# A change to a kernel

A Trainium2 kernel in raw Bass. Each change is traced through the code before it is run; then its result is given, and at the end why.

## The inputs

From the reference program:

~~~python
D_MODEL = 1024
BATCH = 1
SEQ = 512
DEPTH = 2
CHUNK = 64
N_MIXERS = 2
N_SSD_LAYERS = (DEPTH + 1) // 2
N_SWA_LAYERS = DEPTH // 2
EPS = 1e-6
D_FF = 4 * D_MODEL
SSD_HEAD_DIM = 64
SSD_INNER = (3 * D_MODEL) // 2
SSD_HEADS = SSD_INNER // SSD_HEAD_DIM
SSD_GROUPS = 4
SSD_STATE = 128
SSD_CONV = 4
SSD_GN = SSD_GROUPS * SSD_STATE
SSD_CONV_DIM = SSD_INNER + 2 * SSD_GN
SSD_IN = SSD_INNER + SSD_CONV_DIM + SSD_HEADS
SWA_HEAD_DIM = 64
SWA_Q_HEADS = D_MODEL // SWA_HEAD_DIM
SWA_KV_HEADS = 4
SWA_WINDOW = 128
SWA_WINDOW_CHUNKS = SWA_WINDOW // CHUNK
SWA_Q_WIDTH = SWA_Q_HEADS * SWA_HEAD_DIM
SWA_KV_WIDTH = SWA_KV_HEADS * SWA_HEAD_DIM
SWA_IN = SWA_Q_WIDTH + 2 * SWA_KV_WIDTH
MEM_TOKENS = 256
MEM_HEADS = 4
MEM_HEAD_DIM = 128
MEM_WIDTH = MEM_HEADS * MEM_HEAD_DIM
REL_BUCKETS = 32
REL_MAX_DIST = 128
kernel_name = "hybrid_ssd_swa_sink_memxattn_trunk"
~~~

The reference program's inputs, by name, type and shape:

~~~text
x: float32 [1, 512, 1024]
mem: float32 [1, 256, 1024]
ssd_w_in: float32 [1, 1024, 4632]
ssd_conv_w: float32 [1, 4, 2560]
ssd_conv_b: float32 [1, 2560]
ssd_dt_bias: float32 [1, 24]
ssd_A_log: float32 [1, 24]
ssd_D: float32 [1, 24]
ssd_gate_norm: float32 [1, 1536]
ssd_w_out: float32 [1, 2048, 1024]
swa_w_in: float32 [1, 1024, 2048]
swa_sinks: float32 [1, 16]
swa_w_out: float32 [1, 1536, 1024]
rel_bias: float32 [32, 16]
mem_norm: float32 [2, 1024]
w_mem_kv: float32 [2, 1024, 1024]
norm_mix_pre: float32 [2, 1024]
norm_mix_post: float32 [2, 1024]
norm_mlp_pre: float32 [2, 1024]
norm_mlp_post: float32 [2, 1024]
w_up: float32 [2, 1024, 4096]
w_down: float32 [2, 4096, 1024]
~~~

## The kernel

This version passes the check below. Parts that the changes do not touch are left out, as marked.

~~~python
import math
from contextlib import ExitStack
import numpy as np
import concourse.bass as bass
from concourse import mybir
F32 = mybir.dt.float32
F32R = mybir.dt.float32r
ALU = mybir.AluOpType
ACT = mybir.ActivationFunctionType
AX = mybir.AxisListType
P = 128
T, D, FF, M = 512, 1024, 4096, 256
KT, NT, MT = D // P, T // P, M // P
# ... lines 14 to 33 left out
PROD, UP, DOWN = 7, 13, 14
PAIRS, STEPS = 3, 14
# ... lines 36 to 78 left out
M5, M2, M3, M1, M4, M7, M6 = range(PROD)
# ... lines 80 to 88 left out
WEIGHT_SUM = {M2: (0, (5, 11)), M1: (2, (8, 14)), M7: (1, (6, 12)), M6: (3, (10, 16))}
# ... lines 90 to 97 left out
C11, C22, C12, C21 = range(4)
# ... lines 99 to 125 left out
def build(nc, a, out):
    ctx = ExitStack()
    with ctx:
# ... lines 129 to 133 left out
        at = [base]
# ... lines 135 to 151 left out
        after = put("after", [P, P])
# ... lines 153 to 161 left out
        stat = put("stat", [P, 8, 16])
# ... lines 163 to 218 left out
        g_post = put("g_post", [P, D], F32, 8)
# ... lines 220 to 237 left out
        w_sum = put("w_sum", [P, 2, 512], F32, 0)
        o1 = put("o1", [P, 2, 512], F32, 16)
        e_sum = put("e_sum", [P, 2, 512], F32, 20)
        junk1 = put("junk1", [P, D], F32, 24)
# ... lines 242 to 281 left out
        def up_left(r):
# ... lines 283 to 285 left out
            at = (slice(None), slice(4 * kh, 4 * kh + 4), slice(256 * th, 256 * th + 256))
# ... lines 287 to 296 left out
        def halves(t):
            return (o1[:, t, :], o0[:, t, :]) if t < 2 else (o0[:, t, :], e_sum[:, t - 2, :])
# ... lines 299 to 304 left out
        G = [ctx.enter_context(nc.psum_tensor(f"G{i}", [P, 512], F32)) for i in range(4)]
        X = [ctx.enter_context(nc.psum_tensor(f"X{i}", [P, 512], F32)) for i in range(4)]
# ... lines 307 to 316 left out
        BANKS = {M5: (G[0], G[1]), M2: (G[2], G[3]), M3: (G[0], G[1]), M1: (X[0], X[1]), M4: (G[2], G[3]),
# ... lines 318 to 336 left out
        ss0_done, bias0_done, og_done, ss1_done, root_done = (
            sem(n) for n in ("ss0_done", "bias0_done", "og_done", "ss1_done", "root_done"))
        og1_done, h_half, h_done, hs_done, hroot_done = (
            sem(n) for n in ("og1_done", "h_half", "h_done", "hs_done", "hroot_done"))
# ... lines 341 to 366 left out
        prod_tile0 = sem("prod_tile0")
        m5_kept, w_done, c12_kept, e_done, e_full, c21_kept, w_full, late_done = (
            sem(n) for n in ("m5_kept", "w_done", "c12_kept", "e_done", "e_full", "c21_kept", "w_full", "late_done"))
# ... lines 370 to 372 left out
        p_copied, c_made, up_relu = sem("p_copied"), sem("c_made"), sem("up_relu")
# ... lines 374 to 377 left out
        o_sent = sem("o_sent")
        skew = nc.dram_tensor("bias_rows", (QH, CH * REL), F32, kind="Internal").ap()
        cs_rows = nc.dram_tensor("cs_rows", (UNITS, SR * P), F32, kind="Internal").ap()
        tsum = [nc.dram_tensor(f"tsum{i}", (4, FF // 2, 512), F32, kind="Internal").ap() for i in range(2)]
        def product_ready(eng, i, r, t):
            if t == 0:
                eng.wait_ge(prod_tile0, PROD * i + r + 1)
            else:
                eng.wait_ge(panel_done, P_DOWN[i] + 8 * r + 8)
# ... lines 387 to 393 left out
        def _(sp):
            def load(src, blk, q):
                p = 4 * blk + q
                if p < 4 * B_W0 + 2:
                    sp.wait_ge(lo_done, p - 3)
                    if p == 4 * B_MEM + 6:
                        sp.wait_ge(panel_done, 4 * B_Q0 + 4)
                else:
                    sp.wait_ge(lo_done, p - 1)
                sp.dma_start(raw_of(blk, q)[:, :, :], src).then_inc(
# ... lines 404 to 408 left out
            def load_group(g, q):
                if g > 0:
                    sp.wait_ge(lo_done, 4 * B_GRP[g] + q - 3)
                place = raw_of(B_GRP[g], q)
                sp.dma_start(place[:, :, 0:384], cols(SI + 384 * g, 384)[q]).then_inc(raw_in[q], 16)
                sp.dma_start(place[:, :, 384:512], cols(2 * SI + P * g, P)[q]).then_inc(raw_in[q], 16)
            def load_rows(v):
                c = v % NT
                if v == 0:
                    sp.wait_ge(cs_out, 16)
                if v >= 3:
                    sp.wait_ge(s_y, v - 2)
# ... lines 421 to 429 left out
            for t in range(NT):
                sp.dma_start(x_tok[:, t, :], x_of_tile[t]).then_inc(x_in[t], 16)
            for q in range(2):
                load_group(0, q)
            for t in range(MT):
                sp.dma_start(mem_tok[t][:, :], a["mem"][0][P * t:P * t + P, :]).then_inc(mem_in, 16)
# ... lines 436 to 451 left out
            def gains(post, pre, i_post, i_pre):
                sp.dma_start(g_post[:, :], a[post][i_post:i_post + 1, :].to_broadcast([P, D])).then_inc(g_post_in, 16)
                if pre is not None:
                    sp.dma_start(g_pre[:, :], a[pre][i_pre:i_pre + 1, :].to_broadcast([P, D])).then_inc(g_pre_in, 16)
            v = view(a["ssd_w_out"][0], 0, 2)
            x_rows = a["x"][0].rearrange("(t p) d -> t p d", p=P)
            for j in range(2):
                for q in range(8):
                    load(v[q, j], B_W0 + 2 * j + q // 4, q % 4)
                    if (j, q) == (0, 7):
                        sp.wait_ge(y_tr, 12)
                        gains("norm_mix_post", "norm_mlp_pre", 0, 0)
                    elif (j, q) == (1, 3):
                        sp.wait_ge(ma_o, MH)
                        for t in range(NT):
                            sp.dma_start(h[:, t, :], x_rows[t]).then_inc(h_in, 16)
            def right(i, r, q):
                rows = slice(256 * q, 256 * q + 256)
                if r in WEIGHT_SUM:
                    src = tsum[i][WEIGHT_SUM[r][0]][rows, :]
                else:
                    f, j = {M5: (0, 1), M3: (1, 1), M4: (1, 0)}[r]
                    src = a["w_down"][i][2048 * f:2048 * f + 2048, 512 * j:512 * j + 512][rows, :]
                return src.rearrange("(k p) n -> p k n", p=P)
            def mlp(i, blk):
# ... lines 477 to 480 left out
                def block_panel(role, g, q):
                    kh, j = int(role[0]) - 1, 2 + 2 * g + int(role[1]) - 1
                    x = raw_place(role, g, q)
                    sp.dma_start(up_raw[x][:, :, :], up[2 * kh + q, j]).then_inc(ring_in[x % 4], 16)
                for g in range(PAIRS):
                    first = 4 * blk + up_panel(g - 1, 0)
                    if g == 0:
                        sp.wait_ge(panel_done, 4 * blk)
                    for q in range(2):
                        if g > 0:
                            sp.wait_ge(up_sum, 24 * i + 8 * (g - 1) + SUM_IN[P4] + q + 1)
                        block_panel("11", g, q)
                    for role, r in (("12", P7), ("22", P3), ("21", P4)):
                        for q in range(2):
                            if g > 0:
                                sp.wait_ge(lo_done, first + 2 * r + q + 1)
                            elif q == 0 and role != "21":
                                sp.wait_ge(lo_done, 4 * blk + (7 if role == "12" else 8))
                            block_panel(role, g, q)
                for r in range(PROD):
                    if r in WEIGHT_SUM:
                        for x in range(4):
                            sp.wait_ge(sum_in[x], 16 * WEIGHT_SUM[r][1][i])
                    for q in range(8):
                        n = 8 * r + q
                        if n < 4:
                            if n == 2:
                                sp.wait_ge(up_sum, 24 * i + 8 * (PAIRS - 1) + SUM_IN[P4] + 1)
                            else:
                                sp.wait_ge(lo_done, 4 * blk + up_panel(PAIRS - 1, 2 * (P7, P3, P2, P4)[n]) + 1)
                        else:
                            sp.wait_ge(lo_done, P_DOWN[i] + n - 3)
                        if n == 20:
                            sp.wait_ge(panel_done, P_DOWN[i] + 16)
                            sp.wait_ge(h_done, 8 * i + 4)
                            sp.wait_ge(u_tok_done, 8 * i + 4)
# ... lines 517 to 520 left out
                        sp.dma_start(down_raw[n % 4][:, :, :], right(i, r, q)).then_inc(ring_in[n % 4], 16)
            mlp(0, B_F0)
            v = view(a["swa_w_in"][0], QH * CH, 1)
            for q in range(4):
                sp.wait_ge(lo_done, 4 * B_KV + q - 3)
                sp.dma_start(down_raw[q][:, :, :], v[q, 0]).then_inc(ring_in[q], 16)
# ... lines 527 to 531 left out
            for n in range(12):
                load(v[n % 6, n // 6], B_W1 + n // 4, n % 4)
                if n == 7:
                    sp.wait_ge(a_o, NCH)
                    gains("norm_mix_post", "norm_mlp_pre", 1, 1)
            mlp(1, B_F1)
            o = out[0].rearrange("(t p) d -> t p d", p=P)
# ... lines 539 to 547 stand in the diff
            ps.memset(upper[:, :], 1.0).then_inc(pool_step, 1)
            ps.memset(after[:, :], 1.0).then_inc(pool_step, 1)
            ps.wait_ge(pool_step, 3)
            ps.affine_select(out=ident[:, :], in_=ident[:, :], compare_op=ALU.not_equal, fill=1.0,
                             base=0, pattern=[[-1, P]], channel_multiplier=1).then_inc(consts, 1)
# ... lines 553 to 558 left out
            def skip_diagonal(g):
                gh = slice(SR * g, SR * g + SR)
                ps.tensor_tensor(DI[:, :, :], ident[:, :].unsqueeze(1).to_broadcast([P, SR, P]),
                                 bcast[:, 2, gh].unsqueeze(2).to_broadcast([P, SR, P]),
                                 ALU.mult).then_inc(s_di, 1)
            def weight_copy(i, x, r, done):
                rows = slice(512 * r, 512 * r + 512)
                src = a["w_down"][i][0:2048, 0:512] if x < 2 else tsum[i][0 if x == 2 else 2]
                if done:
                    ps.wait_ge(sum_in[r], 16 * done)
                ps.dma_start(tsum[i][x][rows, :], src[rows, :]).then_inc(sum_in[r], 16)
            def weight_add(i, x, f, j, r, done):
                rows = slice(512 * r, 512 * r + 512)
                src = a["w_down"][i][2048 * f:2048 * f + 2048, 512 * j:512 * j + 512][rows, :]
                ps.wait_ge(sum_in[r], 16 * done)
                ps.dma_start(tsum[i][x][rows, :], src, accum_op=ALU.add).then_inc(sum_in[r], 16)
# ... lines 575 to 597 left out
            for v in range(UNITS):
                g, c = divmod(v, NT)
                gh = slice(SR * g, SR * g + SR)
# ... lines 601 to 617 left out
                if c < NT - 1:
# ... lines 619 to 622 left out
                    ps.tensor_tensor(Xdec[n % 2][:, :, :], xtok[v % 2][:, 0:384].rearrange("p (h d) -> p h d", d=HD),
                                     aftdt[:, c, gh].unsqueeze(2).to_broadcast([P, SR, HD]),
                                     ALU.mult).then_inc(s_xdec, 1)
                if 0 < c < NT - 1:
                    ps.wait_ge(s_state, sts(v - 1))
                    ps.wait_ge(s_off, offs(v))
                    ps.tensor_tensor(state[:, :, :], state[:, :, :],
                                     tot[:, c, gh].unsqueeze(2).to_broadcast([P, SR, HD]),
                                     ALU.mult).then_inc(s_decayed, 1)
# ... lines 632 to 636 left out
        def _(act):
# ... lines 638 to 640 left out
            def hi(blk, q):
                if isinstance(blk, int) and 4 * blk + q >= N_PANELS:
                    return
                src = raw_of(blk, q)
# ... lines 645 to 653 left out
                if isinstance(blk, int) and B_MEM <= blk < B_W0:
                    for k in range(2):
                        gain = g_mem[(blk - B_MEM) // 2][:, 2 * q + k:2 * q + k + 1]
                        part = act.activation(whi[q][:, k, :], src[:, k, :], ACT.Copy, scale=gain)
                    part.then_inc(hi_done, 1)
                    return
                act.activation(whi[q][:, :, :], src[:, :, :], ACT.Copy).then_inc(hi_done, 1)
# ... lines 661 to 663 left out
            def token_rms(t, src, junk):
                act.activation(junk, src, ACT.Square, accum_out=tok_rms[:, 0, t:t + 1]).then_inc(tok_sq, 1)
# ... lines 666 to 668 left out
            def u0_hi(k):
                act.wait_ge(tr_ready, k + 1)
                bank = (G + X)[k]
# ... lines 672 to 914 left out
            def first_squares(m, src):
                for t in range(NT):
# ... lines 917 to 919 left out
                        act.wait_ge(ss0_done, 4 * m + t)
                    act.activation((junk1 if m % 2 else junk)[:, 0:512], src(t), ACT.Square,
                                   accum_out=stat[:, 0, 4 * m + t:4 * m + t + 1]).then_inc(ss0_done, 1)
            def norm_out(m, t):
                c = 4 * m + t
# ... lines 925 to 933 stand in the diff
                               accum_out=stat[:, 2, c:c + 1]).then_inc(ss1_done, 1)
                act.wait_ge(ss1_done, c + 1)
                act.wait_ge(bias0_done, m + 1)
                act.activation(stat[:, 3, c:c + 1], stat[:, 2, c:c + 1], ACT.Sqrt, bias=stat[:, 1, c:c + 1],
                               scale=1.0 / D).then_inc(root_done, 1)
            def norm_in(m, t):
                c = 4 * m + t
                act.wait_ge(h_done, c + 1)
                act.activation((junk1 if m % 2 else junk)[:, :], h[:, t, :], ACT.Square,
                               accum_out=stat[:, 5, c:c + 1]).then_inc(hs_done, 1)
                act.wait_ge(hs_done, c + 1)
                act.activation(stat[:, 6, c:c + 1], stat[:, 5, c:c + 1], ACT.Sqrt, bias=eps[:, 0:1],
# ... lines 946 to 952 left out
            def u_copy(i, t):
                act.wait_ge(uhi_ready, U0[2 * i + 2] + 2 * t + 2)
                act.wait_ge(ulo_ready, U0[2 * i + 2] + 2 * t + 2)
                for x in range(2):
                    at = slice(P * t + 64 * x, P * t + 64 * x + 64)
                    cp = act.activation(u_raw[i][:, :, 0:4, at],
# ... lines 959 to 1004 left out
            def mlp(i, f0, blk):
# ... lines 1006 to 1028 left out
                def relu_out(g, c, src):
                    place = up_out(g, c)
                    for t in range(2):
                        at = slice(512 * t, 512 * t + 512)
                        done = act.activation(place[:, at], place[:, at] if src is None else src[t][:, :], ACT.Relu)
                    done.then_inc(up_relu, 1)
                def square_out(g, c):
                    act.wait_ge(up_relu, 12 * i + 4 * g + c + 1)
# ... lines 1037 to 1040 left out
                def up_step(g, k):
# ... lines 1042 to 1059 left out
                    elif k == 2 * P6:
                        up_after(g, 2 * P5 + 1)
                        if g > 0:
                            act.wait_ge(c_made, 2 * (PAIRS * i + g))
# ... lines 1064 to 1073 left out
                    elif k == 2 * P3 + 1:
                        act.wait_ge(c_made, 2 * (PAIRS * i + g) + 2)
# ... lines 1076 to 1085 left out
                def right_hi(n):
                    act.wait_ge(ring_in[n % 4], 16 * (RING_TURNS * i + 2 * PAIRS + n // 4 + 1))
                    act.wait_ge(panel_done, P_DOWN[i] + n - 3)
                    act.activation(whi[n % 4][:, :, :], down_raw[n % 4][:, :, :], ACT.Copy).then_inc(hi_done, 1)
                def left_parts(r, c):
                    if r in SUM_OF:
                        act.wait_ge(left_sum, 16 * i + 4 * SUM_RANK[SUM_OF[r]] + c + 1)
                    else:
                        act.wait_ge(hidsq_done, 24 * i + (16 if r < M3 else 24))
                    if r == M5 and c < 2:
                        act.wait_ge(panel_done, 4 * blk + up_panel(PAIRS - 1, 2 * (P5, P6)[c] + 1) + 1)
# ... lines 1097 to 1118 left out
                for r in range(PROD):
                    for q in range(8):
# ... lines 1121 to 1128 left out
                        if (r, q) == (M2, 0):
                            for t in range(2):
                                product_ready(act, i, M5, t)
                                act.activation(w_sum[:, t, :], BANKS[M5][t][:, :], ACT.Copy).then_inc(m5_kept, 1)
                        elif (r, q) == (M1, 0):
                            for t in range(2):
                                product_ready(act, i, M3, t)
                                act.activation(o1[:, t, :], BANKS[M3][t][:, :], ACT.Copy).then_inc(c12_kept, 1)
                        elif (r, q) == (M7, 0):
                            for t in range(2):
                                product_ready(act, i, M4, t)
                                act.activation(o0[:, 2 + t, :], BANKS[M4][t][:, :], ACT.Copy).then_inc(c21_kept, 1)
# ... lines 1141 to 1244 left out
        def _(dve):
# ... lines 1246 to 1250 left out
            def lo(blk, q):
# ... lines 1252 to 1254 left out
                if isinstance(blk, int) and B_MEM <= blk < B_W0:
                    for k in range(2):
                        gain = g_mem[(blk - B_MEM) // 2][:, 2 * q + k:2 * q + k + 1]
                        part = dve.scalar_tensor_tensor(out=wlo[q][:, k, :], in0=raw_of(blk, q)[:, k, :], scalar=gain,
# ... lines 1259 to 1262 left out
                src = raw_of(blk, q)
# ... lines 1264 to 1268 left out
            def token_norm(t, src, dst):
                dve.wait_ge(tok_root, t + 1)
                link(dve.reciprocal(tok_rms[:, 2, t:t + 1], tok_rms[:, 1, t:t + 1]))
                dve.tensor_scalar(dst, src, tok_rms[:, 2, t:t + 1], None, ALU.mult).then_inc(tok_norm, 1)
            def u0_lo(k):
                dve.wait_ge(uhi_ready, k + 1)
                bank = (G + X)[k]
# ... lines 1276 to 1289 left out
            dve.tensor_scalar(par[:, 92:192], X[2][:, 3 * P:3 * P + 100], 0.5, None, ALU.mult).then_inc(par_done, 1)
            dve.wait_ge(tok_root, NT)
            link(dve.reciprocal(tok_rms[:, 2, NT - 1:NT], tok_rms[:, 1, NT - 1:NT]))
            dve.tensor_scalar(xn[:, NT - 1, 0:P], ident[:, :], tok_rms[:, 2, NT - 1:NT], None,
                              ALU.mult).then_inc(tok_norm, 1)
# ... lines 1295 to 1341 left out
            def maxima(i, B, n):
# ... lines 1343 to 1346 left out
                dve.tensor_scalar(msum[:, 1, j:j + 2], msum[:, 0, j:j + 2], -1.0, None, ALU.mult).then_inc(ma_neg, 1)
# ... lines 1348 to 1354 left out
            def memory_step(i, mp, yh, yl, B, n, next_panel):
# ... lines 1356 to 1361 left out
                dve.tensor_tensor(mp[tp][:, :, :], mp[tp][:, :, :],
                                  msum[:, 3, j:j + 2].unsqueeze(2).to_broadcast([P, 2, M]), ALU.mult).then_inc(ma_p, 1)
# ... lines 1364 to 1369 left out
            def z_out(j, banks):
                for b in banks:
                    dve.wait_ge(z_tanh, 4 * j + b + 1)
                    dve.scalar_tensor_tensor(out=sz[:, b, j, :], in0=tanh[b % 2][:, :], scalar=1.0,
                                             in1=G[b][:, :], op0=ALU.add, op1=ALU.mult).then_inc(bank_free[b], 1)
            def convolve_pair(o, b0, n):
                for b in (b0, b0 + 1):
                    dve.wait_ge(bank_free[b], n + 1)
                for x, w in enumerate((2, 1, 0)):
                    for b in (b0, b0 + 1):
# ... lines 1380 to 1383 left out
                        dve.scalar_tensor_tensor(out=c, in0=xconv[o][:, b, 0:T - (TAPS - 1 - w)],
                                                 scalar=conv_w[:, w, ch:ch + 1], in1=c, op0=ALU.mult,
                                                 op1=ALU.add).then_inc(conv_ready if w == 0 else conv_step, 1)
            def silu_pair(o, b0):
                for b in (b0, b0 + 1):
                    dve.wait_ge(x_tanh, 4 * o + b + 1)
                    dve.scalar_tensor_tensor(out=xconv[o][:, b, :], in0=tanh[b % 2][:, :], scalar=1.0,
                                             in1=conv[b][:, :], op0=ALU.add, op1=ALU.mult).then_inc(xbc_done, 1)
            def unit_masked(v):
# ... lines 1393 to 1395 left out
                dve.tensor_tensor(CBm[:, :], X[2][:, 384:512], upper[:, :], ALU.mult).then_inc(s_cbm, 1)
            def unit_within(v):
# ... lines 1398 to 1409 left out
                dve.tensor_tensor(csrow[v % 3][:, :, :], csrow[v % 3][:, :, :], Kseg[:, :, :],
                                  ALU.mult).then_inc(s_m, 1)
            def unit_state(v):
# ... lines 1413 to 1421 left out
                else:
                    dve.wait_ge(s_decayed, decs(v))
                    dve.tensor_tensor(state[:, :, :], new, state[:, :, :], ALU.add).then_inc(s_state, 1)
            def unit_gate(v):
# ... lines 1426 to 1435 left out
                dve.scalar_tensor_tensor(out=zv, in0=y, scalar=0.5, in1=zv, op0=ALU.mult,
                                         op1=ALU.mult).then_inc(s_gated, 1)
            def gate_scale(g, n=0):
# ... lines 1439 to 1442 left out
                for c in range(NT):
                    v = NT * g + c
                    zv = sz_t[:, c, 384 * g:384 * g + 384]
                    dve.tensor_scalar(zv, zv, gsum[:, 1, v:v + 1], None, ALU.mult).then_inc(gate_done, 1)
# ... lines 1447 to 1451 left out
            def first_steps(blk, q):
                if (blk, q) == (0, 1):
                    dve.wait_ge(dthi_done, 1)
                    dve.tensor_tensor(dtlo, dtw[:, :, :], dthi.bitcast(F32), ALU.subtract).then_inc(dtlo_done, 1)
                    dve.tensor_tensor(pair[:, :], ident[0:2 * SH, 0:SH], ident[0:2 * SH, SH:2 * SH],
                                      ALU.add).then_inc(dtlo_done, 1)
                elif (blk, q) == (1, 0):
                    softplus()
                elif (blk, q) == (1, 3):
                    dve.wait_ge(cs_exp, 1)
                    dve.tensor_tensor(row(R_AFTDT), row(R_AFT), row(R_DT), ALU.mult).then_inc(aftdt_done, 1)
# ... lines 1463 to 1531 left out
                if q == 6:
                    memory_lo(0, ymhi0, ymlo0, BM, MH - 1)
            def first_bias(m):
                dve.wait_ge(ss0_done, 4 * m + 4)
                dve.tensor_scalar(stat[:, 1, 4 * m:4 * m + 4], stat[:, 0, 4 * m:4 * m + 4], 1.0 / D, EPS,
# ... lines 1537 to 1546 stand in the diff
                    dve.wait_ge(h_done, c - 1)
                dve.tensor_tensor(og[t % 2][:, :], X[t][:, :], g_post[:, 512:1024], ALU.mult).then_inc(og1_done, 1)
            def add_out(m, t):
                c = 4 * m + t
                dve.wait_ge(root_done, c + 1)
                link(dve.reciprocal(stat[:, 4, c:c + 1], stat[:, 3, c:c + 1]))
                if m % 2 == 0:
                    dve.wait_ge(bank_free[t], F_DOWN[m] + 1)
                    lower, upper_half = o0[:, t, :], og[t % 2][:, :]
                else:
                    dve.wait_ge(og_done, 4 * (m // 2) + t + 1)
                    lower, upper_half = (halves(t)[1], halves(t)[0]) if t < 2 else halves(t)
                if m == 0:
                    dve.wait_ge(h_in, 16 * NT)
                if m % 2 and t < 2:
                    dve.wait_ge(og1_done, c + 1)
# ... lines 1563 to 1570 stand in the diff
                link(dve.reciprocal(stat[:, 7, c:c + 1], stat[:, 6, c:c + 1]))
                dve.wait_ge(u_tr, c)
                dve.wait_ge(g_pre_in, 16 * (m + 1))
                dve.wait_ge(h_done, c + 1)
                dve.scalar_tensor_tensor(out=u_tok[:, :], in0=h[:, t, :], scalar=stat[:, 7, c:c + 1], in1=g_pre[:, :],
                                         op0=ALU.mult, op1=ALU.mult).then_inc(u_tok_done, 1)
            def u_lo(m, t):
                for x in range(2):
                    at = (slice(None), slice(None), slice(P * t + 64 * x, P * t + 64 * x + 64))
                    dve.wait_ge(uhi_ready, U0[m + 2] + 2 * t + x + 1)
# ... lines 1581 to 1590 stand in the diff
                    add_out(m, 0)
                    scaled(m, 0)
                    gained(m, 1)
                    add_out(m, 1)
# ... lines 1595 to 1601 stand in the diff
                    u_lo(m, 0)
                lo(nb, 0)
# ... lines 1604 to 1610 stand in the diff
                    lo(nb, 2)
                    add_out(m, 3)
                    lo(nb, 3)
                    scaled(m, 3)
                else:
# ... lines 1616 to 1624 left out
            def out_proj(blk, pan, m, nb):
# ... lines 1626 to 1631 left out
                for t in range(NT):
                    dve.wait_ge(ss0_done, 4 * m + t + 1)
                    dve.tensor_tensor(o0[:, t, :], G[t][:, :], g_post[:, 0:512], ALU.mult).then_inc(bank_free[t], 1)
# ... lines 1635 to 1638 left out
            def mlp(i, f0, blk):
                m = 2 * i + 1
                def half_relu(x, b):
                    bank = (G[2 + b // 2] if x else X[b // 2])[:, 256 * (b % 2):256 * (b % 2) + 256]
                    dve.tensor_scalar(hid[:, x, 0, b, :], bank, 0.0, None,
# ... lines 1644 to 1648 left out
                def s_add(n):
                    u = u_raw[i]
                    a11, a12, a21, a22 = (u[:, kh, 0:4, t] for t in (slice(0, 256), slice(256, 512)) for kh in range(2))
                    s1, s2, s4, s3 = (s_raw[i][y][:, :, :] for y in range(4))
                    out_at, x, y, op = ((s1, a21, a22, ALU.add), (s2, s1, a11, ALU.subtract),
# ... lines 1654 to 1678 left out
                def up_step(g, k):
                    if k == 2 * P2:
                        up_after(g, 2 * P6 + 1)
                        dve.wait_ge(p_copied, 2 * (PAIRS * i + g) + 2)
# ... lines 1683 to 1754 left out
                for g in range(PAIRS):
                    for k in range(STEPS):
                        up_step(g, k)
                for r in range(PROD):
                    for q in range(8):
                        if r == M6 and q < 2:
                            late_half(i, q)
# ... lines 1762 to 1767 left out
                        if (r, q) == (M3, 0):
                            for t in range(2):
                                product_ready(dve, i, M2, t)
                                dve.wait_ge(m5_kept, 2 * i + t + 1)
                                dve.tensor_tensor(w_sum[:, t, :], BANKS[M2][t][:, :], w_sum[:, t, :],
                                                  ALU.add).then_inc(w_done, 1)
                        elif (r, q) == (M1, 0):
                            for t in range(2):
                                dve.wait_ge(c12_kept, 2 * i + t + 1)
                                dve.wait_ge(w_done, 2 * i + t + 1)
                                dve.tensor_tensor(e_sum[:, t, :], BANKS[M3][t][:, :], w_sum[:, t, :],
                                                  ALU.subtract).then_inc(e_done, 1)
                        elif (r, q) == (M4, 0):
# ... lines 1781 to 1787 stand in the diff
                                dve.wait_ge(c21_kept, 2 * i + t + 1)
                                dve.wait_ge(w_done, 2 * i + t + 1)
                                dve.tensor_tensor(w_sum[:, t, :], BANKS[M4][t][:, :], w_sum[:, t, :],
                                                  ALU.subtract).then_inc(w_full, 1)
                        elif (r, q) == (M7, 2):
                            dve.wait_ge(g_post_in, 16 * (m + 1))
                            for t in range(NT):
                                dve.wait_ge(ss0_done, 4 * m + t + 1)
                                first = halves(t)[0]
                                dve.tensor_tensor(first, first, g_post[:, 512:1024] if t < 2 else g_post[:, 0:512],
                                                  ALU.mult).then_inc(og_done, 1)
                            first_bias(m)
                        elif (r, q) in ((M6, 1), (M6, 2)):
# ... lines 1801 to 1807 left out
            def keys(x, b, src, sem_):
                dve.tensor_copy(kT[:, b, 256 * x:256 * x + 256], src[:, 256 * b:256 * b + 256]).then_inc(sem_, 1)
# ... lines 1810 to 1816 left out
            def queries(n, blk, j, b):
                group_ready(dve, n, 4 * blk + 4, b)
                kv = slice(CH * (b // 2), CH * (b // 2) + CH)
                for s in range(2):
                    half = slice(CH * s, CH * s + CH)
# ... lines 1822 to 1828 left out
            for s in range(2):
                half = slice(CH * s, CH * s + CH)
                link(dve.tensor_copy(sinkb[half, 0, :], sink_row[half, :].rearrange("p (r s) -> p r s", s=2)[:, :, s]))
            link(dve.tensor_scalar(sinkb[:, 1, :], sinkb[:, 0, :], -1.0, None, ALU.mult))
            part_lo(1, "K")
            dve.wait_ge(bias_in, 32)
            def w_lo(j):
                hf, t = divmod(j, NCH // 2)
                where = (slice(None), slice(4 * hf, 4 * hf + 4), slice(P * t, P * t + P))
# ... lines 1838 to 1840 left out
            def w_biased(u):
# ... lines 1842 to 1846 left out
                for g in range(2):
                    s = X[g][:, 256 * (u % 2):256 * (u % 2) + 256].rearrange("p (r n) -> p r n", r=2)
                    biased = dve.scalar_tensor_tensor(out=sc[u % 2][:, 2 * g:2 * g + 2, 0:w], in0=s[:, :, 0:w],
                                                      scalar=float(CH) ** -0.5,
                                                      in1=bias[:, 4 * hf + 2 * g:4 * hf + 2 * g + 2, P - w:P],
                                                      op0=ALU.mult, op1=ALU.add)
                biased.then_inc(a_sb, 1)
            def w_maxima(u):
                hf, c = divmod(u, NCH)
                w = P if c > 0 else CH
                cols, heads = slice(4 * u, 4 * u + 4), slice(4 * hf, 4 * hf + 4)
                dve.wait_ge(a_sb, u + 1)
                link(dve.tensor_reduce(satt[:, 0, cols], sc[u % 2][:, :, 0:w], AX.X, ALU.max))
                link(dve.scalar_tensor_tensor(out=satt[:, 1, cols], in0=satt[:, 0, cols], scalar=-1.0,
                                              in1=sinkb[:, 1, heads], op0=ALU.mult, op1=ALU.min))
                dve.tensor_tensor(satt[:, 4, cols], satt[:, 1, cols], sinkb[:, 0, heads], ALU.add).then_inc(a_neg, 1)
            def w_norm(u):
                w = P if u % NCH else CH
                cols = slice(4 * u, 4 * u + 4)
                dve.wait_ge(a_exp, 5 * u + 5)
                link(dve.tensor_tensor(satt[:, 5, cols], satt[:, 2, cols], satt[:, 3, cols], ALU.add))
                link(dve.reciprocal(satt[:, 5, cols], satt[:, 5, cols]))
                dve.tensor_tensor(sc[u % 2][:, :, 0:w], sc[u % 2][:, :, 0:w],
                                  satt[:, 5, cols].unsqueeze(2).to_broadcast([P, 4, w]), ALU.mult).then_inc(a_p, 1)
# ... lines 1871 to 1906 left out
                if todo is not None:
                    ahead(*todo)
            for blk in (B_QB, B_Q1):
                for q in range(4):
                    attention_panel(blk, q)
# ... lines 1912 to 1918 stand in the diff
        def _(pe):
            def gemm(n, blk, panels, form, x_wait, free, q0=0, total=None, after_bank=None, go_on=False,
                     first=False):
                total = total or panels
                for q in range(panels):
# ... lines 1924 to 1929 left out
                    for b in range(4):
                        if q == 0:
                            free(b)
                        for k in range(2):
# ... lines 1934 to 1939 left out
                            for x, (o, st, mv, fresh) in enumerate(todo):
                                if first and (q, b, k, x) == (0, 0, 1, 2):
                                    pe.wait_ge(lo_done, 1)
                                mm = pe.matmul(o, st, mv, start=(kt == 0 and fresh and not go_on),
# ... lines 1944 to 1950 left out
            def bank(f):
                return lambda b: pe.wait_ge(bank_free[b], f)
            def last_panels(n, blk, total, form, x_wait, q0, after):
                for t in range(NT):
                    for x, q in enumerate(range(total - 4, total)):
# ... lines 1956 to 1960 left out
                        for k in range(2):
                            for o, st, mv, fresh in form(t, s, k, 2 * q + k):
# ... lines 1963 to 1969 left out
            def turn_u(m, t, f):
# ... lines 1971 to 1980 left out
                elif t == 1:
                    pe.wait_ge(c21_kept, m + 1)
                    pe.wait_ge(w_full, m + 1)
                elif t == 2:
                    pe.wait_ge(ulo_ready, U0[m + 2] + 2)
                    if m % 2 == 0:
                        pe.wait_ge(u_raw_done, 2 * m + 1)
# ... lines 1988 to 1994 stand in the diff
                        tr = pe.transpose(U_BANK[t][x][:, 64 * k:64 * k + 64], u_tok[half, P * k:P * k + P],
                                          ident[half, half])
                tr.then_inc(u_tr, 1)
            def turn_behind(m, f):
# ... lines 1999 to 2004 left out
            def split(m, n, blk, form, f):
                for half in range(2):
                    for q in range(4):
                        if half == 0:
                            pe.wait_ge(lo_done, 4 * blk + q + 1)
                        if q == 0:
                            pe.wait_ge(ulo_ready, U0[m + 2] + 4 * half + 4)
                            if m % 2 == half:
                                pe.wait_ge(og1_done, 4 * m + 2)
                            elif m % 2 == 0:
                                pe.wait_ge(u_raw_done, 2 * m + 2)
                        for b in range(4):
                            for k in range(2):
                                for o, st, mv, fresh in form(half, b, q, k, 2 * q + k):
                                    mm = pe.matmul(o, st, mv, start=(q == 0 and k == 0 and fresh),
# ... lines 2020 to 2034 left out
            def half_still(half, b, s, k, kt, o=None):
                o = half_bank(half, b) if o is None else o
                cols, toks = slice(P * b, P * b + P), slice(256 * half, 256 * half + 256)
# ... lines 2038 to 2040 left out
            def half_keys_values(half, b, s, k, kt):
# ... lines 2042 to 2044 left out
                rows = slice(P * (2 * half + b - 2), P * (2 * half + b - 2) + P)
# ... lines 2046 to 2048 left out
            def tokens_still(x_of, banks):
                def form(b, s, k, kt):
                    xh, xl = x_of(kt, slice(P * b, P * b + P))
# ... lines 2052 to 2265 left out
            for blk in range(B_W0):
# ... lines 2267 to 2273 left out
                free = bank(blk) if blk > 0 else lambda b: pe.wait_ge(ulo_ready, b + 1)
# ... lines 2275 to 2305 left out
            gemm(N_W0, B_W0, 8, tokens_still(y0_of, G), y0_wait, bank(F_W0), after_bank=y0_behind)
# ... lines 2307 to 2311 left out
            def mlp(i, f0, blk):
# ... lines 2313 to 2319 left out
                def up_product(g, r):
                    hi_u, lo_u = up_left(r)
                    for q in range(2):
# ... lines 2323 to 2325 left out
                        for y in range(4):
                            o = UP_BANKS[r][y // 2][:, 256 * (y % 2):256 * (y % 2) + 256]
                            cols = slice(P * y, P * y + P)
                            for k in range(2):
                                kt, fresh = 2 * q + k, r in (P1, P5) and (q, y % 2, k) == (0, 0, 0)
                                pe.matmul(o, whi[s][:, k, cols], hi_u[:, kt, :], start=fresh, stop=False,
# ... lines 2332 to 2337 left out
                for g in range(PAIRS):
# ... lines 2339 to 2341 left out
                    else:
                        pe.wait_ge(up_relu, 12 * i + 4 * (g - 1) + C11 + 1)
# ... lines 2344 to 2347 left out
                    else:
                        pe.wait_ge(up_relu, 12 * i + 4 * (g - 1) + C12 + 1)
                    up_product(g, P5)
                    pe.wait_ge(p_copied, 2 * (PAIRS * i + g) + 1)
# ... lines 2352 to 2355 left out
                    pe.wait_ge(c_made, 2 * (PAIRS * i + g) + 1)
                    if g == 0:
                        pe.wait_ge(s_lo_done, 4 * i + 4)
                    up_product(g, P7)
                    up_product(g, P3)
                    pe.wait_ge(c_made, 2 * (PAIRS * i + g) + 2)
                    up_product(g, P4)
# ... lines 2363 to 2369 stand in the diff
                                  stop=False, skip_group_check=True)
                        pe.matmul(o, lo_at[:, kt, rows], whi[s][:, k, :], start=False, stop=False,
                                  skip_group_check=True)
                        mm = pe.matmul(o, hi_at[:, kt, rows], wlo[s][:, k, :], start=False,
                                       stop=(q == 7 and k == 1), skip_group_check=True)
# ... lines 2375 to 2389 left out
                pe.wait_ge(up_relu, 12 * i + 4 * (PAIRS - 1) + C21 + 1)
                product(M2, 8)
                pe.wait_ge(m5_kept, 2 * i + 2)
                product(M3, 8)
                pe.wait_ge(half_free, 4 * i + 4)
                product(M1, 8)
                pe.wait_ge(w_done, 2 * i + 2)
                product(M4, 8)
                pe.wait_ge(e_full, 2 * i + 2)
                product(M7, 8)
                pe.wait_ge(ulo_ready, U0[2 * i + 2] + 8)
                product(M6, 4)
                m = 2 * i + 1
                for t in range(2):
                    for q in range(4, 8):
                        if t == 0:
                            operands(M6, q)
                        mm = block_product(M6, t, q)
# ... lines 2408 to 2417 left out
            gemm(N_QA, B_QA, 4, weights_still(u_of), u_wait(U0[3]), bank(F_QA))
            def w_scores(j):
# ... lines 2420 to 2425 left out
                for c in (c0, c0 + 1):
                    w = P if c > 0 else CH
                    for r in range(2):
                        for g in range(2):
                            kv = slice(CH * g, CH * g + CH)
# ... lines 2431 to 2493 left out
            gemm(N_QB, B_QB, 4, weights_still(u_of), u_wait(U0[3]), bank(F_QB), after_bank=attention_behind(B_QB))
            gemm(N_Q1, B_Q1, 4, weights_still(u_of), u_wait(U0[3]), bank(F_Q1), after_bank=attention_behind(B_Q1))
# ... lines 2496 to 2504 left out
            gemm(N_W1, B_W1, 6, tokens_still(y1_of, G), y1_wait, bank(F_W1),
# ... lines 2506 to 2528 left out
~~~

## The check

Each version is built for the chip and then run in the instruction-level simulator with its race detector on. The run must end, and the outputs must be finite and agree with the reference within bounds. A version can fail by a data race, a semaphore race, a deadlock, NaN or inf, wrong values, a read of memory that it has not written, or a refusal by the build. The simulator fills memory that was never written with NaN and refuses most reads of bytes that still belong to an earlier tile. The race detector takes semaphore waits and drains, with what follows from them, as order. Queue order serves between TensorE's matmuls and transposes, except in the row-tile case below; on another engine it does not order a compute instruction's write after an earlier compute instruction's read, whatever the distance. It also counts as data races, when nothing orders them, two engines on one PSUM bank and 32-partition quadrant, reads included; two matmuls from different row tiles of one tiling mode into one bank and quadrant; and two Pool instructions in which different Q7 cores both read or both write the same 16 partitions, the cores being counted from each operand's start partition. A wait on an engine's compute instruction covers its earlier compute instructions. Most reads of SBUF or PSUM bytes last written under another tensor's name are refused, padding included.

## Change 1, to the kernel above

~~~diff
--- before.py
+++ after.py
@@ -539,9 +539,13 @@
             for t in range(NT):
                 sp.wait_ge(h_half, 12 + t + 1)
                 sp.dma_start(o[t][:, 0:512], h[:, t, 0:512]).then_inc(o_sent, 16)
+                if t == NT - 1:
+                    sp.wait_ge(h_half, 12 + NT + 1)
+                    sp.dma_start(o[t][:, 512:768], h[:, t, 512:768]).then_inc(o_sent, 16)
+                at = slice(768 if t == NT - 1 else 512, 1024)
                 sp.wait_ge(h_done, 12 + t + 1)
-                sp.dma_start(o[t][:, 512:1024], h[:, t, 512:1024]).then_inc(o_sent, 16)
-            sp.wait_ge(o_sent, 16 * 2 * NT)
+                sp.dma_start(o[t][:, at], h[:, t, at]).then_inc(o_sent, 16)
+            sp.wait_ge(o_sent, 16 * (2 * NT + 1))
         @block.gpsimd
         def _(ps):
             ps.memset(ident[:, :], 0.0).then_inc(pool_step, 1)
@@ -925,9 +929,12 @@
                 if m % 2 == 0:
                     group_ready(act, N_OUT[m] + 1, E_NORM[m], t)
                     src, scrap = X[t][:, :], junk
+                elif t < 2:
+                    act.wait_ge(late_done, 2 * (m // 2) + t + 1)
+                    src, scrap = halves(t)[1], junk1
                 else:
-                    act.wait_ge(late_done, 4 * (m // 2) + t + 1)
-                    src, scrap = halves(t)[1], junk1
+                    product_ready(act, m // 2, M6, t - 2)
+                    src, scrap = X[t][:, :], junk1
                 if t == 0:
                     act.wait_ge(ss0_done, 4 * m + 4)
                 act.activation(scrap[:, 0:512], src, ACT.Square,
@@ -1537,10 +1544,16 @@
                                   ALU.mult, ALU.add).then_inc(bias0_done, 1)
             def gained(m, t):
                 c = 4 * m + t
-                dve.wait_ge(ss1_done, c + 1)
+                if m == 3 and t >= 2:
+                    product_ready(dve, 1, M6, t - 2)
+                else:
+                    dve.wait_ge(ss1_done, c + 1)
                 if m % 2:
                     late = halves(t)[1]
-                    dve.tensor_tensor(late, late, g_post[:, 0:512] if t < 2 else g_post[:, 512:1024],
+                    if t >= 2:
+                        dve.wait_ge(e_full, 2 * (m // 2) + t - 1)
+                    dve.tensor_tensor(late, late if t < 2 else X[t][:, :],
+                                      g_post[:, 0:512] if t < 2 else g_post[:, 512:1024],
                                       ALU.mult).then_inc(og1_done, 1)
                     return
                 if c >= 2:
@@ -1563,8 +1576,13 @@
                 dve.scalar_tensor_tensor(out=h[:, t, 0:512], in0=lower, scalar=stat[:, 4, c:c + 1],
                                          in1=h[:, t, 0:512], op0=ALU.mult, op1=ALU.add).then_inc(h_half, 1)
                 dve.wait_ge(og1_done, c + 1)
-                dve.scalar_tensor_tensor(out=h[:, t, 512:1024], in0=upper_half, scalar=stat[:, 4, c:c + 1],
-                                         in1=h[:, t, 512:1024], op0=ALU.mult, op1=ALU.add).then_inc(h_done, 1)
+                if c == 15:
+                    dve.scalar_tensor_tensor(out=h[:, t, 512:768], in0=upper_half[:, 0:256], scalar=stat[:, 4, c:c + 1],
+                                             in1=h[:, t, 512:768], op0=ALU.mult, op1=ALU.add).then_inc(h_half, 1)
+                at = slice(768 if c == 15 else 512, 1024)
+                dve.scalar_tensor_tensor(out=h[:, t, at], in0=upper_half[:, at.start - 512:512],
+                                         scalar=stat[:, 4, c:c + 1], in1=h[:, t, at], op0=ALU.mult,
+                                         op1=ALU.add).then_inc(h_done, 1)
             def scaled(m, t):
                 c = 4 * m + t
                 dve.wait_ge(hroot_done, c + 1)
@@ -1581,10 +1599,9 @@
                     dve.tensor_tensor(ulo[at], U_BANK[t][x][:, :].rearrange("p (k n) -> p k n", k=KT),
                                       uhi[at].bitcast(F32), ALU.subtract).then_inc(ulo_ready, 1)
             def late_half(i, t):
-                product_ready(dve, i, M7 if t < 2 else M6, t % 2)
-                bank, part = (X[t], w_sum[:, t, :]) if t < 2 else (X[t], e_sum[:, t - 2, :])
-                dve.wait_ge(w_full if t < 2 else e_full, 2 * i + t % 2 + 1)
-                dve.tensor_tensor(halves(t)[1], bank[:, :], part, ALU.add).then_inc(late_done, 1)
+                product_ready(dve, i, M7, t)
+                dve.wait_ge(w_full, 2 * i + t + 1)
+                dve.tensor_tensor(halves(t)[1], X[t][:, :], w_sum[:, t, :], ALU.add).then_inc(late_done, 1)
             def boundary(m, nb):
                 if m % 2 == 0:
                     gained(m, 0)
@@ -1595,7 +1612,6 @@
                 scaled(m, 1)
                 if m % 2:
                     u_lo(m, 0)
-                    late_half(m // 2, 2)
                     gained(m, 2)
                 else:
                     gained(m, 2)
@@ -1604,7 +1620,6 @@
                 u_lo(m, 1)
                 add_out(m, 2)
                 if m % 2:
-                    late_half(m // 2, 3)
                     lo(nb, 1)
                     scaled(m, 2)
                     gained(m, 3)
@@ -1781,7 +1796,8 @@
                             for t in range(2):
                                 product_ready(dve, i, M1, t)
                                 dve.wait_ge(e_done, 2 * i + t + 1)
-                                dve.tensor_tensor(e_sum[:, t, :], BANKS[M1][t][:, :], e_sum[:, t, :],
+                                dve.wait_ge(up_relu, 12 * i + 4 * (PAIRS - 1) + C12 + 1)
+                                dve.tensor_tensor(BANKS[M6][t][:, :], BANKS[M1][t][:, :], e_sum[:, t, :],
                                                   ALU.add).then_inc(e_full, 1)
                         elif (r, q) == (M7, 0):
                             for t in range(2):
@@ -1912,7 +1928,6 @@
             out_proj(B_W1, 6, 2, B_F1)
             mlp(1, F_F1, B_F1)
             for t in range(2, NT):
-                late_half(1, t)
                 gained(3, t)
                 add_out(3, t)
         @block.tensor
@@ -1988,7 +2003,7 @@
                 elif m % 2 == 0:
                     pe.wait_ge(og1_done, 4 * m + 4)
                 else:
-                    pe.wait_ge(late_done, 2 * m + 2)
+                    pe.wait_ge(og1_done, 4 * m + 4)
                 for k in range(KT):
                     for x in range(2):
                         half = slice(64 * x, 64 * x + 64)
@@ -2363,7 +2378,7 @@
                 def block_product(r, t, q):
                     hi_at, lo_at = left(r, q // 2)
                     rows, o = slice(P * t, P * t + P), BANKS[r][t][:, :]
-                    s, fresh = q % 4, r not in (M3, M4, M7)
+                    s, fresh = q % 4, r not in (M3, M4, M7, M6)
                     for k in range(2):
                         kt = 2 * (q % 2) + k
                         pe.matmul(o, hi_at[:, kt, rows], whi[s][:, k, :], start=(fresh and q == 0 and k == 0),
~~~

### Trace

1. The hunks in order.
- SP output loop: tile 3's upper half of `h` goes out in two DMAs (512:768, 768:1024); new wait `h_half >= 12 + NT + 1`; final `o_sent` count 16*9.
- ACT `norm_out`, odd m: t<2 waits `late_done >= 2*(m//2)+t+1`; t>=2 waits `product_ready(act, m//2, M6, t-2)` and squares PSUM `X[t]` into `junk1`.
- DVE `gained`: for m==3, t>=2 the wait on `ss1_done` becomes `product_ready(dve, 1, M6, t-2)`; odd m, t>=2 waits `e_full` and reads `X[t]`, writing `e_sum[:, t-2, :]`.
- DVE `add_out`: c==15 splits the upper half, one extra `h_half` increment.
- `late_half` keeps only t<2 (`X[t]`, `w_sum`); three hunks drop the calls for t=2,3.
- DVE at (M4,0): `M1 + e_sum` goes into `BANKS[M6][t]` instead of `e_sum`; new wait on `up_relu`.
- PE `turn_u`, last branch, odd m: `late_done >= 2m+2` becomes `og1_done >= 4m+4`.
- PE `block_product`: M6 no longer `fresh`, so no `start`.

2. Which banks are `BANKS[M6]`? The second line of the table is left out. The old `late_half` paired `product_ready(..., M6, t % 2)` with `X[t]` for t>=2, and M7 with `X[t]` for t<2. So M6 tile 0 lands in `X[2]`, tile 1 in `X[3]`, each [128, 512] fp32, one full bank over four quadrants.

3. SP counts. `add_out` increments `h_half` once per c, so c=15 brings it to 16 with the lower half and the new instruction to 17. SP at t=3 waits 12+3+1=16, then 12+4+1=17, then `h_done >= 16`. `h_done` is still one per c. DMAs: 2*4+1=9, final wait 144. All increments of `h_half` come from DVE, so 17 is met only by the 512:768 write. For c=15, `upper_half` = `halves(3)[1]` = `e_sum[:, 1, :]`; slices 0:256 against `h` 512:768 and `768-512`=256:512 against 768:1024 are 256 wide on both sides. The two writes cover disjoint columns. This hunk is consistent.

4. `late_done` counts. Two increments per layer now: values 1,2 for i=0, and 3,4 for i=1. ACT waits 1,2 at m=1 and 2+t+1 = 3,4 at m=3, which match. The PE wait on `2m+2` would have needed 4 at m=1 and is replaced. Any other wait on `late_done` would be in left-out lines.

5. PE wait `og1_done >= 4m+4`, m=1: value 8, given by `gained(1, 3)`. `U_BANK` is left out. `gained(1,3)` waits `ss1_done >= 8`, so it follows ACT's square of `X[3]`, and is itself DVE's last read of that bank. In `boundary`, `gained(m, 3)` comes before `scaled(m, 3)`, which produces the `u_tok` for the tile-3 transposes. No cycle arises from this wait.

6. The seed in PSUM. `dve.tensor_tensor(BANKS[M6][t], BANKS[M1][t], e_sum[:, t, :], ALU.add)` has one PSUM input and an fp32 PSUM output, both legal for VectorE. Is it ordered before M6's matmuls? `pe.wait_ge(e_full, 2 * i + 2)` precedes `product(M7, 8)`, and M6 follows on the PE queue, so yes. Earlier readers of `X[2]`, `X[3]`: the new wait `up_relu >= 12i+8+2+1` = 11, 23 covers the relu of C12 in the last pair; `UP_BANKS` is left out, so the match of bank and relu cannot be read.

7. Does M6 add onto the seed? With `fresh` false no M6 matmul has `start`. The Trainium skill, "PSUM — Partial Sum Buffer", states that VectorE writes leave the written-bits alone, and that a matmul without the first flag adds where the bit is set and overwrites where it is clear. The bits come from the last matmuls into `X[2]`, `X[3]`. `up_product` sets `start` only at `(q, y % 2, k) == (0, 0, 0)` and then writes both 256-column halves of each bank, which would leave all 512 columns set if those banks are among `UP_BANKS`. That table is left out, so wrong values here are neither shown nor excluded.

8. `gained`, m=1, t=2 (c=6). It waits `ss1_done >= 7`, the increment of ACT's `Square` on `X[2]`, which itself waited `prod_tile0 >= 7`. So PE write, ACT read and DVE read of `X[2]` are in a chain. For t=3: ACT waits `panel_done >= P_DOWN[0]+56`, increments `ss1_done` to 8, DVE waits 8. The write to `e_sum[:, t-2, :]` after DVE's own read at (M4,0) needs a wait: `e_full >= 0+2-1`=1 and 2. Both present. Layer 0 holds.

9. `gained`, m=3, t=2 (c=14). The `e_full` waits are 2+2-1=3 and 4, covering the `e_sum` reuse. The other wait is now `product_ready(dve, 1, M6, 0)`: `prod_tile0 >= 7+6+1` = 14. ACT in `norm_out(3, 2)` waits `product_ready(act, 1, M6, 0)`: the same `prod_tile0 >= 14`. Then ACT runs `act.activation(scrap[:, 0:512], src, ACT.Square, ...)` with `src = X[2][:, :]`, and DVE runs `dve.tensor_tensor(late, X[t][:, :], ...)` on the same `X[2]`. Both read all 128 partitions of one bank.

10. Does anything else order these two reads? On DVE before `gained(3,2)`: the latest ACT-fed waits printed are `root_done >= c+1` in `add_out(3,0)`, `add_out(3,1)`, values 13, 14, and `ss1_done` 13, 14. ACT's square of `X[2]` gives `ss1_done` 15 and then `root_done` 15. The wait `root_done >= 15` sits in `add_out(3, 2)`, which follows `gained(3, 2)` in `for t in range(2, NT): gained(3, t); add_out(3, t)`. So DVE's read is not after ACT's. Is ACT's read after DVE's? `norm_out` waits on no `og1_done`; the removed `late_done` wait was the link that kept ACT off this data until DVE had read the bank, and ACT then read SBUF `e_sum`, not PSUM. `norm_in(3, 1)`, if ACT runs it, waits `h_done >= 14`, which comes from `add_out(3,1)`, earlier than `gained(3,2)`. ACT's loop around `norm_out` is left out, but the diff adds no wait there. The same PSUM page warns that ScalarE and VectorE on one bank and quadrant collide even when both only read, and the check counts that pair as a data race. The suspicion ends in a failure.

11. m=3, t=3 (c=15). DVE has passed `root_done >= 15` in `add_out(3,2)`, which covers only ACT's tile 2. Both engines then wait `panel_done >= P_DOWN[1]+56` and read `X[3]`; `root_done >= 16` comes after `gained(3,3)`. A second unordered pair of the same kind.

12. Weighing. The counts in steps 3 to 5 agree, and no new operand is illegal, so a refusal or hang is not expected. The seed of step 7 could give wrong values, but rests on left-out lines and would show only in the outputs. The pair in steps 9 and 10 lacks an ordering wait on every schedule, since the detector goes by waits, not timing. It should be met at `X[2]` in the last layer's tile 2, before the run ends. The forecast is a PSUM bank conflict between ACT's `Square` and DVE's `gained` read.

Verdict before the run: it fails with a data race (chance of passing: 4 in 100).

### Result

The version failed with a data race.

~~~text
PsumBankConflict: PSUM bank conflict (core 0): DVE READ(X2) and the earlier Activation READ(X2) both use PSUM bank 6, partitions 0-31, and nothing orders them: the earlier instruction is Activation instruction #1099 and engine DVE is only synchronized with Activation instructions through #1098.
Prior Instruction I-3670 : ACT Activation wait:S[prod_tile0]>=14 out=[dt.float32@junk1_199_set:[[1024, 128], [1, 512]], dt.float32@stat_75_set+46:[[128, 128], [1, 1]]] in=[dt.float32@X2_set:[[512, 128], [1, 512]], 0, 1, 0] func=ActivationFunctionType.Square  update:S[ss1_done]++1
Current Instruction I-6259 : DVE TensorTensor wait:S[e_full]>=3 out=[dt.float32@e_sum_198_set:[[1024, 128], [1, 512]]] in=[dt.float32@X2_set:[[512, 128], [1, 512]], dt.float32@g_post_158_set+512:[[1024, 128], [1, 512]]] op=AluOpType.mult  update:S[og1_done]++1
~~~

## Trying a fix

Steps 9 and 10 found this fault: Activation #1099 (I-3670), the `Square` that raises `ss1_done`, and DVE's I-6259 in `gained(3, 2)` share `X[2]`, bank 6. DVE is synchronized only through #1098. Waiting on `ss1_done` orders both this pair and step 11's `X[3]`.

~~~diff
--- before.py
+++ after.py
@@ -1545,8 +1545,5 @@
             def gained(m, t):
                 c = 4 * m + t
-                if m == 3 and t >= 2:
-                    product_ready(dve, 1, M6, t - 2)
-                else:
-                    dve.wait_ge(ss1_done, c + 1)
+                dve.wait_ge(ss1_done, c + 1)
                 if m % 2:
                     late = halves(t)[1]
~~~

DVE waits for `ss1_done` 15 and 16, so each read follows the `Square` on its bank and, through it, the M6 products. The squares wait for nothing from the matching `gained`, so no cycle should arise. The same order already ran clean at m=1. What remains is the last output's counts, which agree in step 3, and the seeded bits of step 7, whose wrong values would show only at the end. Chance of passing: 88 in 100.

The patched version passed the check.

The run confirms that `ss1_done` orders both reads. It shows no second fault, and the seeded banks gave values within bounds in the simulator; the patched version was not run on a chip. The patch cures the fault. It takes back only the change's new wait in `gained`, the branch for `m == 3`, and with it the overlap of DVE's product with ACT's `Square` in the last layer. In place of the patch, an `og1_done` wait in `norm_out` for `m == 3` and `t >= 2` could order them the other way; beside the patch's `ss1_done` wait it would be a cycle. That was not run.

## Why change 1 failed

The rule, from the check's own terms and the Trainium skill, "PSUM — Partial Sum Buffer": two engines may not use one bank and quadrant at once, reads included. Before the change only DVE's `late_half` read this product from the bank; ACT squared the SBUF copy behind `late_done`.

A chip would be harmed where the reads overlap: that page reports status 1004 and mostly wrong data for colliding readers.

The trace in hindsight. Steps 9 and 10 decided it, and both hold.

Step 2 inferred M6's banks from the old `late_half`; the message confirms `X2` for tile 0. Steps 5, 6 and 7 rested on left-out tables (`U_BANK`, `UP_BANKS`), and step 10 on left-out call sites of `norm_out`, `add_out(3, 0)` and `add_out(3, 1)`; "through #1098" bears step 10 out.

The patched version keeps the seeded M6 banks without `start` and passes, so the doubt of step 7 is settled for the simulator, not for the chip. The `X[3]` pair of step 11 was never reported, because the first run stopped at `X[2]`; the patched version orders it with `ss1_done >= 16`.

To carry over. When a change lets ScalarE and VectorE both access one PSUM bank and quadrant, even if both only read, check that waits order one access after the other, directly or through other instructions; two waits on the producer's semaphore alone do not order the two readers.
